# Reordering the software pipeline of the expert loop: expert-weight loads, token gathering, slot lookup and output projection across the five engines

A Trainium2 kernel in raw Bass, reviewed for correctness before it was run.

## The reference

~~~python
import jax, jax.numpy as jnp
from jax import lax
import numpy as np
D_MODEL = 1024
BATCH = 1
SEQ = 256
DEPTH = 1
DEC_BATCH = 8
DEC_SEQ = 1
PAST_LEN = 2048
PAGE_SIZE = 128
POOL_WIDTH = 1024
POOL_WINDOWS = (2, 4, 8, 16)
POOL_GROUPS = len(POOL_WINDOWS)
POOL_GROUP_WIDTH = POOL_WIDTH // POOL_GROUPS
POOL_BUF = max(POOL_WINDOWS) - 1
RET_HEADS = 4
RET_QK_DIM = D_MODEL // RET_HEADS
RET_V_DIM = 2 * D_MODEL // RET_HEADS
RET_QK_WIDTH = RET_HEADS * RET_QK_DIM
RET_V_WIDTH = RET_HEADS * RET_V_DIM
RET_CHUNK = 128
ROPE_BASE = 10000.0
IN_SIZES = (POOL_WIDTH, RET_QK_WIDTH, RET_QK_WIDTH, RET_V_WIDTH, RET_V_WIDTH, D_MODEL, D_MODEL)
IN_WIDTH = sum(IN_SIZES)
IN_SPLITS = tuple(int(s) for s in np.cumsum(IN_SIZES)[:-1])
N_EXPERTS = 32
TOP_K = 4
D_EXPERT = D_MODEL
SWIGLU_LIMIT = 7.0
SWIGLU_ALPHA = 1.702
N_MOD = 6
EPS = 1e-6
kernel_name = "pool_retention_moe_adaln_decode_step"
def rmsnorm(x, g=None):
    xf = x.astype(jnp.float32)
    y = xf * lax.rsqrt(jnp.mean(xf * xf, axis=-1, keepdims=True) + EPS)
    if g is not None:
        y = y * g.astype(jnp.float32)
    return y.astype(x.dtype)
def retention_log_decay():
    return jnp.log(1.0 - jnp.power(2.0, -5.0 - jnp.arange(RET_HEADS, dtype=jnp.float32)))
def rotary(x, pos):
    half = x.shape[-1] // 2
    inv = jnp.power(ROPE_BASE, -jnp.arange(half, dtype=jnp.float32) / half)
    ang = pos.astype(jnp.float32)[:, None] * inv[None, :]
    cos, sin = jnp.cos(ang), jnp.sin(ang)
    x1, x2 = x[..., :half], x[..., half:]
    return jnp.concatenate([x1 * cos - x2 * sin, x2 * cos + x1 * sin], axis=-1)
def pool_mixer(u, buf, pos0, w_pool, pool_scale):
    T = u.shape[1]
    L = POOL_BUF
    ext = jnp.concatenate([buf.astype(jnp.float32), u.astype(jnp.float32)], axis=1)
    cs = jnp.concatenate([jnp.zeros_like(ext[:, :1]), jnp.cumsum(ext, axis=1)], axis=1)
    end = cs[:, L + 1:L + 1 + T]
    pos = pos0 + jnp.arange(T, dtype=jnp.int32)
    outs = []
    for gi, w in enumerate(POOL_WINDOWS):
        sl = slice(gi * POOL_GROUP_WIDTH, (gi + 1) * POOL_GROUP_WIDTH)
        start = cs[:, L + 1 - w:L + 1 - w + T, sl]
        cnt = jnp.minimum(w, pos + 1).astype(jnp.float32)[None, :, None]
        pooled = (end[..., sl] - start) / cnt - ext[:, L:, sl]
        outs.append(jnp.einsum('btc,cd->btd', pooled, w_pool[gi].astype(jnp.float32)))
    y = jnp.concatenate(outs, axis=-1) * pool_scale.astype(jnp.float32)
    new_buf = ext[:, -L:]
    return y.astype(u.dtype), new_buf
def retention_block(q, k, v, S, log_gamma):
    C = q.shape[2]
    i = jnp.arange(C, dtype=jnp.float32)
    diff = i[:, None] - i[None, :]
    lg = log_gamma[:, None, None]
    decay = jnp.where(diff[None] >= 0, jnp.exp(lg * jnp.maximum(diff, 0.0)[None]), 0.0)
    scores = jnp.einsum('bhid,bhjd->bhij', q, k) * decay[None]
    q_dec = q * jnp.exp(log_gamma[:, None] * (i + 1.0)[None])[None, :, :, None]
    o = jnp.einsum('bhij,bhjv->bhiv', scores, v) + jnp.einsum('bhid,bhdv->bhiv', q_dec, S)
    k_dec = k * jnp.exp(log_gamma[:, None] * (C - 1.0 - i)[None])[None, :, :, None]
    S_new = jnp.exp(log_gamma * C)[None, :, None, None] * S + jnp.einsum('bhjd,bhjv->bhdv', k_dec, v)
    return o, S_new
def retention(q, k, v, S0, log_gamma):
    B, H, T, _ = q.shape
    C = RET_CHUNK if T % RET_CHUNK == 0 else T
    NC = T // C
    def to_chunks(a):
        return jnp.moveaxis(a.reshape(B, H, NC, C, a.shape[-1]), 2, 0)
    def step(S, qkv):
        qc, kc, vc = qkv
        o, S = retention_block(qc, kc, vc, S, log_gamma)
        return S, o
    S, o = lax.scan(step, S0, (to_chunks(q), to_chunks(k), to_chunks(v)))
    o = jnp.moveaxis(o, 0, 2).reshape(B, H, T, -1)
    return o, S
def token_mixer(h, pool_buf, ret_state, pos0, w_in, w_pool, pool_scale, w_up_pool, w_up_ret, w_out):
    B, T, _ = h.shape
    proj = h @ w_in
    u, q, k, v, g_ret, g_a, g_b = jnp.split(proj, IN_SPLITS, axis=-1)
    y_a, new_buf = pool_mixer(u, pool_buf, pos0, w_pool, pool_scale)
    pos = pos0 + jnp.arange(T, dtype=jnp.int32)
    def heads(a, d):
        return jnp.transpose(a.astype(jnp.float32).reshape(B, T, RET_HEADS, d), (0, 2, 1, 3))
    qh = rotary(heads(q, RET_QK_DIM), pos)
    kh = rotary(heads(k, RET_QK_DIM), pos) * (RET_QK_DIM ** -0.5)
    vh = heads(v, RET_V_DIM)
    o, S_new = retention(qh, kh, vh, ret_state.astype(jnp.float32), retention_log_decay())
    o = rmsnorm(o)
    o = jnp.transpose(o, (0, 2, 1, 3)).reshape(B, T, RET_V_WIDTH)
    y_b = (jax.nn.silu(g_ret.astype(jnp.float32)) * o).astype(h.dtype)
    merged = jax.nn.sigmoid(g_a) * (y_a @ w_up_pool) + jax.nn.sigmoid(g_b) * (y_b @ w_up_ret)
    return merged @ w_out, new_buf, S_new
def moe(h, w_router, b_router, w_expert_in, b_expert_in, w_expert_out, b_expert_out):
    B, T, D = h.shape
    xf = h.reshape(B * T, D)
    logits = (xf @ w_router + b_router).astype(jnp.float32)
    top_val, top_idx = lax.top_k(logits, TOP_K)
    top_w = jax.nn.softmax(top_val, axis=-1)
    comb = jnp.sum(jax.nn.one_hot(top_idx, N_EXPERTS, dtype=jnp.float32) * top_w[..., None], axis=1)
    y = jnp.zeros((B * T, D), jnp.float32)
    for e in range(N_EXPERTS):
        hh = (xf @ w_expert_in[e] + b_expert_in[e]).astype(jnp.float32)
        gate = jnp.minimum(hh[:, :D_EXPERT], SWIGLU_LIMIT)
        lin = jnp.clip(hh[:, D_EXPERT:], -SWIGLU_LIMIT, SWIGLU_LIMIT)
        act = ((lin + 1.0) * gate * jax.nn.sigmoid(SWIGLU_ALPHA * gate)).astype(h.dtype)
        y = y + comb[:, e:e + 1] * (act @ w_expert_out[e] + b_expert_out[e]).astype(jnp.float32)
    return y.astype(h.dtype).reshape(B, T, D)
def layer(x, c, pool_buf, ret_state, pos0, w_ada, b_ada, norm1_g, w_in, w_pool, pool_scale,
          w_up_pool, w_up_ret, w_out, norm2_g, w_router, b_router,
          w_expert_in, b_expert_in, w_expert_out, b_expert_out):
    mod = jax.nn.silu(c) @ w_ada + b_ada
    sh1, sc1, gt1, sh2, sc2, gt2 = jnp.split(mod[:, None, :], N_MOD, axis=-1)
    h = rmsnorm(x, norm1_g) * (1.0 + sc1) + sh1
    mix, new_buf, new_state = token_mixer(h, pool_buf, ret_state, pos0, w_in, w_pool, pool_scale,
                                          w_up_pool, w_up_ret, w_out)
    x = x + gt1 * mix
    h = rmsnorm(x, norm2_g) * (1.0 + sc2) + sh2
    x = x + gt2 * moe(h, w_router, b_router, w_expert_in, b_expert_in, w_expert_out, b_expert_out)
    return x, new_buf, new_state
def setup_inputs(seed: int = 0) -> dict:
    key = jax.random.key(seed)
    ks = jax.random.split(key, 24)
    f32 = jnp.float32
    D, E, F = D_MODEL, N_EXPERTS, D_EXPERT
    def nrm(k, shape, scale):
        return jax.random.normal(k, shape, f32) * scale
    return {
        "x_prompt": nrm(ks[0], (BATCH, SEQ, D), 1.0),
        "x_sample": nrm(ks[1], (DEC_BATCH, DEC_SEQ, D), 1.0),
        "c_prompt": nrm(ks[2], (BATCH, D), 1.0),
        "c_sample": nrm(ks[3], (DEC_BATCH, D), 1.0),
        "state_pool": nrm(ks[4], (DEPTH, DEC_BATCH, POOL_BUF, POOL_WIDTH), 1.0),
        "state_ret": nrm(ks[5], (DEPTH, DEC_BATCH, RET_HEADS, RET_QK_DIM, RET_V_DIM), 1.0),
        "w_ada": nrm(ks[6], (DEPTH, D, N_MOD * D), 0.5 * D ** -0.5),
        "b_ada": nrm(ks[7], (DEPTH, N_MOD * D), 0.02),
        "norm1_g": 1.0 + nrm(ks[8], (DEPTH, D), 0.1),
        "w_in": nrm(ks[9], (DEPTH, D, IN_WIDTH), D ** -0.5),
        "w_pool": nrm(ks[10], (DEPTH, POOL_GROUPS, POOL_GROUP_WIDTH, POOL_GROUP_WIDTH), POOL_GROUP_WIDTH ** -0.5),
        "pool_scale": 1.0 + nrm(ks[11], (DEPTH, POOL_WIDTH), 0.1),
        "w_up_pool": nrm(ks[12], (DEPTH, POOL_WIDTH, D), POOL_WIDTH ** -0.5),
        "w_up_ret": nrm(ks[13], (DEPTH, RET_V_WIDTH, D), RET_V_WIDTH ** -0.5),
        "w_out": nrm(ks[14], (DEPTH, D, D), D ** -0.5),
        "norm2_g": 1.0 + nrm(ks[15], (DEPTH, D), 0.1),
        "w_router": nrm(ks[16], (DEPTH, D, E), D ** -0.5),
        "b_router": nrm(ks[17], (DEPTH, E), 0.01),
        "w_expert_in": nrm(ks[18], (DEPTH, E, D, 2 * F), D ** -0.5),
        "b_expert_in": nrm(ks[19], (DEPTH, E, 2 * F), 0.01),
        "w_expert_out": nrm(ks[20], (DEPTH, E, F, D), F ** -0.5),
        "b_expert_out": nrm(ks[21], (DEPTH, E, D), 0.01),
        "final_norm_g": 1.0 + nrm(ks[22], (D,), 0.1),
    }
def reference(x_prompt, x_sample, c_prompt, c_sample, state_pool, state_ret,
              w_ada, b_ada, norm1_g, w_in, w_pool, pool_scale, w_up_pool, w_up_ret, w_out,
              norm2_g, w_router, b_router, w_expert_in, b_expert_in, w_expert_out, b_expert_out,
              final_norm_g):
    xp, xs = x_prompt, x_sample
    pool_p, ret_p, pool_s, ret_s = [], [], [], []
    for l in range(DEPTH):
        weights = (w_ada[l], b_ada[l], norm1_g[l], w_in[l], w_pool[l], pool_scale[l],
                   w_up_pool[l], w_up_ret[l], w_out[l], norm2_g[l], w_router[l], b_router[l],
                   w_expert_in[l], b_expert_in[l], w_expert_out[l], b_expert_out[l])
        buf0 = jnp.zeros((xp.shape[0], POOL_BUF, POOL_WIDTH), jnp.float32)
        S0 = jnp.zeros((xp.shape[0], RET_HEADS, RET_QK_DIM, RET_V_DIM), jnp.float32)
        xp, nb_p, ns_p = layer(xp, c_prompt, buf0, S0, 0, *weights)
        xs, nb_s, ns_s = layer(xs, c_sample, state_pool[l], state_ret[l], PAST_LEN, *weights)
        pool_p.append(nb_p.astype(x_prompt.dtype))
        ret_p.append(ns_p.astype(x_prompt.dtype))
        pool_s.append(nb_s.astype(state_pool.dtype))
        ret_s.append(ns_s.astype(state_ret.dtype))
    y_prompt = rmsnorm(xp, final_norm_g)
    y_sample = rmsnorm(xs, final_norm_g)
    new_pool_prompt = jnp.stack(pool_p, axis=0)
    new_ret_prompt = jnp.stack(ret_p, axis=0)
    new_pool_sample = jnp.stack(pool_s, axis=0)
    new_ret_sample = jnp.stack(ret_s, axis=0)
    return (y_prompt, y_sample, new_pool_prompt, new_ret_prompt, new_pool_sample, new_ret_sample)
_drawn_inputs = setup_inputs
def setup_inputs(seed=0):
    import zlib
    import numpy as np
    out = dict(_drawn_inputs(seed))
    spreads = {}
    factors = {'pool_scale': 2.763, 'b_router': 7.716, 'b_expert_in': 29.991, 'b_expert_out': 36.611}
    for name, (base, spread) in spreads.items():
        noise = np.random.default_rng([zlib.crc32(name.encode()), seed]).standard_normal(out[name].shape)
        drawn = base * np.exp(spread * noise) if base else spread * noise
        out[name] = __import__('jax').numpy.asarray(drawn.astype(out[name].dtype))
    for name, factor in factors.items():
        out[name] = (out[name] * factor).astype(out[name].dtype)
    return out
~~~

## The kernel before

This version passed the check below.

Parts that the change does not touch are left out, as marked.

~~~python
from contextlib import ExitStack
import numpy as np
import concourse.bass as bass
from concourse import mybir
F32 = mybir.dt.float32
F32R = mybir.dt.float32r
BF16 = mybir.dt.bfloat16
U32 = mybir.dt.uint32
I32 = mybir.dt.int32
ALU = mybir.AluOpType
ACT = mybir.ActivationFunctionType
AX = mybir.AxisListType.X
P = 128
D = 1024
KC = D // P
TP, TS = 256, 8
T = TP + TS
NB = 1 + TS
COL = 512
HEADS, QK, VD = 4, 256, 512
IN_W = 9 * D
NCH = IN_W // P
U0, Q0, K0, V0, G0, GA0, GB0 = 0, 8, 16, 24, 40, 56, 64
WINDOWS = (2, 4, 8, 16)
BUF = 15
E = 32
TOPK = 4
LIMIT, ALPHA, EPS = 7.0, 1.702, 1e-6
PAST = 2048
GROUP = 32
ADA_CHUNKS = 12
ADA_FIRST = 4
ADA_TURNED = (7, 2, 3)
IN_BLOCKS = IN_W // COL
RING = 3
PAD = 16
EXT = PAD + TP
POOL_GW = D // len(WINDOWS)
SMALL_LOADS = 9
SKIP = 4096.0
SLOTS = 64
ITEMS = E + T * TOPK // SLOTS
SLOT_STEPS = 2
CHUNKS = 6
GAMMA = [float(np.exp(np.log(np.float32(1) - np.float32(2) ** np.float32(-5 - h)))) for h in range(HEADS)]
TILES = [(0, P), (P, P), (TP, TS)]
CONST = {}
# ... lines 48 to 54 left out
CONST_W = _at
def constant_table():
# ... lines 57 to 73 left out
    put("eye8", np.tile(np.eye(TS).reshape(1, -1), (P, 1)))
    put("iota", np.tile(np.arange(P), (P, 1)))
    put("cntinv", np.tile(np.stack([1.0 / np.minimum(w, np.arange(TP) + 1) for w in WINDOWS]).reshape(1, -1), (P, 1)))
    put("selc", np.concatenate([np.eye(NB)[:, :1].repeat(TP, 1), np.eye(NB)[:, 1:]], 1))
    put("tokv", np.arange(P)[:, None] + P * np.arange(4)[None, :])
    put("slot", np.tile(np.arange(P) % SLOTS, (P, 1)))
    put("half", SKIP + (np.arange(P) // SLOTS)[:, None])
    put("eye96", np.tile(np.eye(E), (3, 1)))
    return t
def trunk_kernel(nc, x_prompt, x_sample, c_prompt, c_sample, state_pool, state_ret, w_ada, b_ada, norm1_g, w_in,
# ... lines 84 to 86 left out
    expert_rows = nc.dram_tensor("expert_rows", (T * TOPK, D), F32, kind="Internal").ap()
    ctx = ExitStack()
    with ctx:
# ... lines 90 to 146 left out
        top[0] = work
        moe_ring = list(ring) + [new(f"moe_ring{s}", [P, KC, COL]) for s in range(RING, CHUNKS)]
        moe5_at = top[0] - size([P, KC, COL])
        xg = new("xg", [P, COL])
# ... lines 151 to 163 left out
        slot_u = new("slot_u", [P, 1], U32)
        slots_u = new("slots_u", [P, ITEMS + 1], U32)
        slots_w = new("slots_w", [P, ITEMS + 1])
        routew = new("routew", [P, KC, E])
        rbias = new("rbias", [P, E])
# ... lines 169 to 180 left out
        cum_f = new("cum_f", [P, E])
        cum_i = new("cum_i", [P, E], I32)
        item_e = new("item_e", [P, ITEMS + 1])
        item_live = new("item_live", [P, ITEMS + 1])
        item_base = new("item_base", [P, ITEMS + 1])
        item_i = new("item_i", [P, ITEMS + 1], I32)
        combT = new("combT", [E, T])
        gate_rows = new("gate_rows", [NB, D])
# ... lines 189 to 197 left out
        b_half = at("b_half", [96, 2 * D], rows_at, BF16)
        item_due = at("item_due", [P, ITEMS + 1, E], act_at)
        y_out = [at(f"y_out{t}", [P, D], rows_at + 4096 * t) for t in range(3)]
        y_sq = at("y_sq", [P, D], rows_at + 12288)
        ps = ctx.enter_context(nc.psum_tensor("ps", [P, 8, 512], F32))
# ... lines 203 to 211 left out
        def sem(name):
            return ctx.enter_context(nc.semaphore(name))
# ... lines 214 to 250 left out
        counted, items_summed, xg_taken = sem("counted"), sem("items_summed"), sem("xg_taken")
        moe_loaded = [sem(f"moe_loaded{s}") for s in range(CHUNKS)]
        chunk_used = [sem(f"chunk_used{s}") for s in range(CHUNKS)]
        picked_ready, slots_ready, slots_taken = sem("picked_ready"), sem("slots_ready"), sem("slots_taken")
        bias_sel_ready, xg_ready, xg_turned, xgT_ready = sem("bias_sel_ready"), sem("xg_ready"), sem("xg_turned"), sem("xgT_ready")
        hidden_taken, glu_ready, sig_ready, glu_step, act_ready = sem("hidden_taken"), sem("glu_ready"), sem("sig_ready"), sem("glu_step"), sem("act_ready")
# ... lines 257 to 276 left out
        def _(sp):
# ... lines 278 to 280 left out
            for at_load, (kind, n) in enumerate(order):
                s = at_load % RING
                if at_load >= RING:
                    before, m = order[at_load - RING]
                    if before == "ada":
                        sp.wait_ge(ada_ready, m + 1)
                    else:
# ... lines 288 to 293 left out
                s = b % RING
                if b == 0:
                    sp.wait_ge(ada_ready, ADA_CHUNKS)
                elif b < RING:
                    sp.wait_ge(in_ready[3], IN_BLOCKS - RING + 1 + b)
                else:
                    sp.wait_ge(s_stored[s], 16 * (b // RING))
                    sp.wait_ge(so_done, HEADS * (b - RING + 1))
                sp.dma_start(ring[s][:], state_ret[0, b].rearrange("h (c p) v -> p (h c) v", p=P)).then_inc(loaded[s], 16)
            late = [("pool", w_pool[0].rearrange("g (c p) n -> p (g c) n", p=P))]
            for c in range(2):
                late.append(("up", columns(w_up_pool[0], c)))
                for r in range(2):
                    late.append(("up", columns(w_up_ret[0, r * D:(r + 1) * D], c)))
            late += [("out", columns(w_out[0], c)) for c in range(2)]
            freed = {3: (mix_ready, KC), 4: (up_ready, 4), 5: (up_ready, 4), 6: (up_ready, 4), 7: (up_ready, 8), 8: (up_ready, 8)}
            for j, (kind, src) in enumerate(late):
                n = TS + j
                s = n % RING
                if j < RING:
                    sp.wait_ge(s_stored[s], 16 * (n // RING))
                    sp.wait_ge(so_done, HEADS * (n - RING + 1))
                else:
                    sp.wait_ge(*freed[j])
                dst = ring[s][:]
                if kind == "pool":
                    dst = ring[s][:].rearrange("p k n -> p (k n)")[:, 0:KC * POOL_GW].rearrange("p (k n) -> p k n", n=POOL_GW)
                sp.dma_start(dst, src).then_inc(loaded[s], 16)
            def expert(e, j):
                if j < 4:
                    src = w_expert_in[0, e, 2 * P * j:2 * P * (j + 1)].rearrange("(p a) n -> p (a n)", a=2)
                else:
                    src = w_expert_out[0, e, COL * (j - 4):COL * (j - 3)].rearrange("(p a) n -> p (a n)", a=4)
                sp.dma_start(moe_ring[j][:].rearrange("p k n -> p (k n)"), src).then_inc(moe_loaded[j], 16)
            sp.wait_ge(out_ready, KC)
            sp.wait_ge(x1_ready, KC)
            for j in range(CHUNKS):
                if j == CHUNKS - 1:
                    sp.wait_ge(bias_split, 1)
                expert(0, j)
            sp.wait_ge(routes_ready, 1)
            ends = [sp.value_load(cum_i[0:1, 0:1], min_val=1, max_val=ITEMS)]
            for e in range(1, E + 1):
                if e < E:
                    for j in range(4):
                        sp.wait_ge(chunk_used[j], ends[0])
                        expert(e, j)
                if e >= 2:
                    for j in range(4, CHUNKS):
                        sp.wait_ge(chunk_used[j], ends[1])
                        expert(e - 1, j)
                if e < E:
                    ends = [sp.value_load(cum_i[0:1, e:e + 1], min_val=1, max_val=ITEMS), ends[0]]
            items = sp.value_load(cum_i[0:1, E - 1:E], min_val=E, max_val=ITEMS)
            for j in range(RING):
                sp.wait_ge(chunk_used[j], items)
                sp.sem_inc(sp_pace, 1)
            sp.wait_ge(rows_free, items + 1)
            sp.sem_inc(sp_pace, 1)
            for t, (t0, n) in enumerate(TILES):
                sp.dma_start(ring[t][0:n].rearrange("p k n -> p (k n)"),
                             expert_rows[t0 * TOPK:(t0 + n) * TOPK].rearrange("(p k) n -> p (k n)", k=TOPK)).then_inc(rows_in, 16)
            for t, (t0, n) in enumerate(TILES):
                sp.wait_ge(y_ready, t + 1)
                dst = y_prompt[0, t0:t0 + n] if t < 2 else y_sample[:, 0]
                sp.dma_start(dst, y_out[t][0:n]).then_inc(y_stored, 16)
            sp.wait_ge(y_stored, 48)
            sp.wait_ge(tail_stored, 48)
            for par in range(2):
                sp.wait_ge(state_stored[par], 16 * HEADS)
            for s in range(RING):
                sp.wait_ge(s_stored[s], 16 * len(range(s, TS, RING)))
        @block.tensor
        def _(pe):
            def turn(out, in_):
                return nc.tensor.transpose(out, in_, ident[0:in_.shape[0], 0:in_.shape[0]])
            pe.wait_ge(const_in, 16)
            pe.wait_ge(small_in, 16 * SMALL_LOADS)
            turn(ps[:, 6, 0:72], rows72[:]).then_inc(vec_turned, 1)
            for k in range(KC):
                if k >= 2:
                    pe.wait_ge(x_copied, k - 1)
                for t, (t0, n) in enumerate(TILES):
                    mm = turn(ps[:, k % 2, t0:t0 + n], xtok[0:n, t, k * P:(k + 1) * P])
                mm.then_inc(x_turned, 1)
            for g in range(2):
                for k in range(4):
                    mm = turn(ps[:, 2 + g, k * 120:(k + 1) * 120], spool[:, (4 * g + k) * P:(4 * g + k + 1) * P])
                mm.then_inc(pool_turned, 1)
            pe.wait_ge(c_silu, 1)
            for k in range(KC):
                mm = turn(ps[:, 7, k * NB:(k + 1) * NB], csil[:, k * P:(k + 1) * P])
            mm.then_inc(c_turned, 1)
            def sum_squares(base):
# ... lines 388 to 563 left out
                    t0, n = TILES[t]
                    if g >= 4:
                        pe.wait_ge(copied[g % 2], g // 2 - 1)
                    for k in range(4):
                        mm = turn(ps[0:n, g % 4, k * P:(k + 1) * P], src[:, 4 * half + k, t0:t0 + n])
                    mm.then_inc(turned, 1)
            rows_of(xT, x1_turned, x1_copied)
            pe.wait_ge(h_ready, 2 * (KC + 1))
            pe.wait_ge(route_in, 32)
            for t, (t0, n) in enumerate(TILES):
                for k in range(KC):
                    mm = nc.tensor.matmul(ps[0:n, 4, t * E:(t + 1) * E], h2T[:, k, t0:t0 + n], routew[:, k, :], start=(k == 0), stop=(k == KC - 1))
                mm.then_inc(logit_ready, 1)
            for c in x1_copied:
                pe.wait_ge(c, 3)
            rows_of(h2T, h2_turned, h2_copied)
            for g in range(2):
                pe.wait_ge(x1_ready, KC)
                for k in range(4):
                    mm = turn(ps[0:NB, 6 + g, k * P:(k + 1) * P], modT[:, 40 + 4 * g + k, :])
                mm.then_inc(gates_turned, 1)
            pe.wait_ge(mask_sum, 1)
            for s in range(3):
                mm = nc.tensor.matmul(ps[0:E, 4, 3 * E:3 * E + 1], maskt[:, s, :], ones[:, 0:1], start=(s == 0), stop=(s == 2))
            mm.then_inc(counted, 1)
            for t in range(3):
                for s in range(t + 1):
                    mm = nc.tensor.matmul(ps[:, 5, t * E:(t + 1) * E], const("upper") if s == t else ones, maskt[:, s, :],
                                          start=(s == 0), stop=(s == t))
            mm.then_inc(ranked, 1)
            pe.wait_ge(items_summed, 1)
            nc.tensor.matmul(ps[:, 4, 0:E], item_nb[:], const("upper", E)[:, 0:E], start=True, stop=False)
            nc.tensor.matmul(ps[:, 4, 0:E], item_nb[:], const("ident", E)[:, 0:E], start=False, stop=True).then_inc(counted, 1)
            pe.wait_ge(prep_ready, 3)
            for t, (t0, n) in enumerate(TILES):
                mm = turn(ps[0:E, 6, t0:t0 + n], combt[0:n, t, :])
            mm.then_inc(comb_turned, 1)
            pe.wait_ge(routes_ready, 1)
            for c in h2_copied:
                pe.wait_ge(c, 3)
            items = pe.value_load(cum_i[0:1, E - 1:E], min_val=E, max_val=ITEMS)
            def pick(q, e):
                pe.wait_ge(picked_ready, 3 * q + 3)
                for t, (t0, n) in enumerate(TILES):
                    for g in range(2):
                        mm = nc.tensor.matmul(ps[SLOTS * g:SLOTS * (g + 1), 6, :], picked[0:n, t, 0:SLOTS], rows[0:n, t, g * COL:(g + 1) * COL],
                                              start=(t == 0), stop=(t == 2))
                mm.then_inc(xg_ready, 1)
                for t in range(3):
                    values = slot_v[:, t, 0, :] if e is None else slot_v[:, t, bass.ds(e, 1), :].rearrange("p a b -> p (a b)")
                    mm = nc.tensor.matmul(ps[:, 5, 0:2], picked[:, t, :], values, start=(t == 0), stop=(t == 2))
                mm.then_inc(slots_ready, 1)
            def turn_gathered(q):
                pe.wait_ge(xg_taken, q + 1)
                for c in range(2):
                    for a in range(2):
                        mm = turn(ps[:, 3, (2 * c + a) * P:(2 * c + a + 1) * P], xg[:, 2 * P * c:2 * P * (c + 1)].rearrange("s (p a) -> s a p", a=2)[:, a, :])
                mm.then_inc(xg_turned, 1)
            def side(bank, g):
                return ps[SLOTS * g:SLOTS * (g + 1), bank, :]
            def biases(q):
                pe.wait_ge(bias_sel_ready, q + 1)
                pe.wait_ge(hidden_taken, 2 * q + 2)
                for bank in range(2):
                    for g in range(2):
                        c = 2 * bank + g
                        nc.tensor.matmul(side(bank, g), bias_sel[:], bsplit[:, c * COL:(c + 1) * COL], start=True, stop=False)
            def hidden(j, e):
                pe.wait_ge(moe_loaded[j], e * 16 + 16)
                w = moe_ring[j][:].rearrange("p k n -> p (k n)").rearrange("p (a n) -> p a n", a=2)
                for a in range(2):
                    for bank in range(2):
                        for g in range(2):
                            c = 2 * bank + g
                            mm = nc.tensor.matmul(side(bank, g), xgT[:, 2 * j + a, :], w[:, a, c * COL:(c + 1) * COL],
                                                  start=False, stop=(j == 3 and a == 1))
                mm.then_inc(chunk_used[j], 1)
            def turn_hidden(q):
                pe.wait_ge(act_ready, q + 1)
                for a in range(4):
                    mm = turn(ps[:, 4, a * P:(a + 1) * P], act[:].rearrange("s (p a) -> s a p", a=4)[:, a, :])
                mm.then_inc(act_turned, 1)
            def outward(q, e):
                pe.wait_ge(act_taken, q + 1)
                pe.wait_ge(eo_taken, q + 1)
                for h in range(2):
                    pe.wait_ge(moe_loaded[4 + h], e * 16 + 16)
                    w = moe_ring[4 + h][:].rearrange("p k n -> p (k n)").rearrange("p (a n) -> p a n", a=4)
                    for a in range(4):
                        for g in range(2):
                            mm = nc.tensor.matmul(side(2, g), actT[:, 4 * h + a, :], w[:, a, g * COL:(g + 1) * COL],
                                                  start=(h == 0 and a == 0), stop=(h == 1 and a == 3))
                    mm.then_inc(chunk_used[4 + h], 1)
            pick(0, None)
            turn_gathered(0)
            second = pe.value_load(item_i[0:1, 1:2], min_val=0, max_val=E - 1)
            biases(0)
            pe.wait_ge(xgT_ready, 1)
            hidden(0, 0)
            hidden(1, 0)
            pe.wait_ge(slots_taken, SLOT_STEPS)
            pick(1, second)
            hidden(2, 0)
            turn_gathered(1)
            hidden(3, 0)
            with pe.Fori(1, items) as q:
                before = pe.value_load(item_i[0:1, bass.ds(q - 1, 1)], min_val=0, max_val=E - 1)
                e = pe.value_load(item_i[0:1, bass.ds(q, 1)], min_val=0, max_val=E - 1)
                after = pe.value_load(item_i[0:1, bass.ds(q + 1, 1)], min_val=0, max_val=E - 1)
                biases(q)
                pe.wait_ge(xgT_ready, q + 1)
                hidden(0, e)
                turn_hidden(q - 1)
                hidden(1, e)
                pe.wait_ge(slots_taken, SLOT_STEPS * q + SLOT_STEPS)
                pick(q + 1, after)
                hidden(2, e)
                turn_gathered(q + 1)
                hidden(3, e)
                outward(q - 1, before)
            last = pe.value_load(item_i[0:1, bass.ds(items - 1, 1)], min_val=0, max_val=E - 1)
            turn_hidden(items - 1)
            outward(items - 1, last)
            pe.wait_ge(eo_taken, items + 1)
            pe.wait_ge(small_in, 16 * (SMALL_LOADS + 2))
            for t, (t0, n) in enumerate(TILES):
                b = 4 * (t % 2)
                if t == 2:
                    pe.wait_ge(y_step, 1)
                if t == 1:
                    pe.wait_ge(xgT_ready, items + 1)
                for h in range(2):
                    nc.tensor.matmul(ps[0:n, b + h, :], combT[:, t0:t0 + n], b_out[:, h * COL:(h + 1) * COL], start=True, stop=True)
                    mm = nc.tensor.matmul(ps[0:n, b + 2 + h, :], const("selc", NB)[:, t0:t0 + n], gate_rows[:, h * COL:(h + 1) * COL], start=True, stop=True)
                mm.then_inc(bo_ready, 1)
        @block.scalar
        def _(act_e):
            def load(dst, src):
                act_e.dma_start(dst, src).then_inc(small_in, 16)
            act_e.dma_start(ct[:], consts).then_inc(const_in, 16)
            load(xtok[:, 0:2, :], x_prompt[0].rearrange("(t p) d -> p t d", p=P))
            load(xtok[0:TS, 2, :], x_sample[:, 0])
            load(rows72[0:48], b_ada[0].rearrange("(a p) -> a p", p=P))
            load(rows72[48:56], norm1_g[0].rearrange("(a p) -> a p", p=P))
            load(rows72[56:64], norm2_g[0].rearrange("(a p) -> a p", p=P))
            load(rows72[64:72], pool_scale[0].rearrange("(a p) -> a p", p=P))
            load(crow[0:1], c_prompt)
            load(crow[1:NB], c_sample)
            load(spool[:], state_pool[0].rearrange("b t d -> (b t) d"))
            act_e.wait_ge(small_in, 16 * SMALL_LOADS)
            nc.scalar.activation(csil[:], crow[:], ACT.Silu).then_inc(c_silu, 1)
            for k in range(KC):
                act_e.wait_ge(x_turned, k + 1)
                nc.scalar.copy(xT[:, k, :], ps[:, k % 2, 0:T]).then_inc(x_copied, 1)
            for g in range(2):
                act_e.wait_ge(pool_turned, g + 1)
                for k in range(4):
                    mv = nc.scalar.copy(extS[:, 4 * g + k, :, 0:BUF], ps[:, 2 + g, k * 120:(k + 1) * 120].rearrange("p (b t) -> p b t", t=BUF))
                mv.then_inc(pool_copied, 1)
            def squares(base):
                for k in range(KC):
# ... lines 725 to 739 left out
            with act_e.Fori(0, IN_BLOCKS // RING) as i:
                for s in range(RING):
                    for j in (0, 2):
                        act_e.wait_ge(in_ready[j], i * RING + (s + 1))
                        nc.scalar.copy(projT[:, bass.ds((i * RING + s) * 4 + j, 1), :].rearrange("p a t -> p (a t)"), ps[:, j, 0:T]).then_inc(in_taken[j], 1)
            act_e.wait_ge(pool_done, 1)
            for g in range(12):
# ... lines 747 to 796 left out
            for i in range(3):
                act_e.dma_start(b_full[32 * i:32 * i + 32], b_expert_in[0]).then_inc(bias_in, 16)
            load(b_out[:], b_expert_out[0])
            load(g_final[:], final_norm_g.unsqueeze(0).broadcast_to([P, D]))
            squares(KC)
            def rows_out(dst, turned, copied):
                for g in range(0, 6, 2):
                    t, half = g // 2, g % 2
                    n = TILES[t][1]
                    act_e.wait_ge(turned, g + 1)
                    nc.scalar.copy(dst[0:n, t, half * COL:(half + 1) * COL], ps[0:n, g % 4, :]).then_inc(copied[0], 1)
            rows_out(x1_rows, x1_turned, x1_copied)
            modulate(h2T, scale2, 24, 2)
            act_e.wait_ge(bias_split, 1)
            rows_out(rows, h2_turned, h2_copied)
            for c in h2_copied:
                act_e.wait_ge(c, 3)
            for t, (t0, n) in enumerate(TILES):
                act_e.wait_ge(exp_in, t + 1)
                nc.scalar.activation(wk[0:n, 0:TOPK], top8[0:n, 0:TOPK], ACT.Exp, bias=small[0:n, 0:1], accum_out=small[0:n, 1:2]).then_inc(exp_out, 1)
            for g in range(2):
                act_e.wait_ge(gates_turned, g + 1)
                nc.scalar.copy(gate_rows[:, g * COL:(g + 1) * COL], ps[0:NB, 6 + g, :]).then_inc(prep_ready, 1)
            act_e.sem_inc(eo_taken, 1)
            act_e.wait_ge(routes_ready, 1)
            items = act_e.value_load(cum_i[0:1, E - 1:E], min_val=E, max_val=ITEMS)
            def take_gathered(q):
                act_e.wait_ge(xg_turned, q + 1)
                nc.scalar.copy(xgT[:].rearrange("p (g k) s -> p k g s", g=2), ps[:, 3, :].rearrange("p (k g s) -> p k g s", k=4, g=2)).then_inc(xgT_ready, 1)
            def squash(q):
                act_e.wait_ge(glu_ready, q + 1)
                nc.scalar.activation(glu_s[:], glu_g[:], ACT.Sigmoid, scale=ALPHA).then_inc(sig_ready, 1)
            def take_hidden(q):
                act_e.wait_ge(act_turned, q + 1)
                nc.scalar.copy(actT[:].rearrange("p (g a) s -> p a g s", g=2), ps[:, 4, :].rearrange("p (a g s) -> p a g s", a=4, g=2)).then_inc(act_taken, 1)
            def take_outward(q):
                act_e.wait_ge(chunk_used[5], q + 1)
                act_e.wait_ge(rows_free, q + 1)
                act_e.wait_ge(slots_taken, SLOT_STEPS * q + SLOT_STEPS)
                nc.scalar.activation(ostage[:], ps[:, 2, :], ACT.Copy, scale=slots_w[:, bass.ds(q, 1)]).then_inc(eo_taken, 1)
            take_gathered(0)
            act_e.wait_ge(chunk_used[3], 1)
            take_gathered(1)
            squash(0)
            with act_e.Fori(1, items) as q:
                take_hidden(q - 1)
                act_e.wait_ge(chunk_used[3], q + 1)
                take_gathered(q + 1)
                squash(q)
                take_outward(q - 1)
            take_hidden(items - 1)
            take_outward(items - 1)
            for t, (t0, n) in enumerate(TILES):
                act_e.wait_ge(y_sumsq, 2 * t + 1)
                nc.scalar.activation(y_sq[0:n], y_out[t][0:n], ACT.Square, accum_out=small[0:n, 2:3]).then_inc(y_std, 1)
                act_e.wait_ge(y_sumsq, 2 * t + 2)
                nc.scalar.activation(small[0:n, 3:4], small[0:n, 3:4], ACT.Sqrt).then_inc(y_std, 1)
        @block.vector
        def _(dve):
            done = [0]
            def step(ins):
                done[0] += 1
                ins.then_inc(dve_step, 1)
                dve.wait_ge(dve_step, done[0])
            tt, ts, stt, cp = nc.vector.tensor_tensor, nc.vector.tensor_scalar, nc.vector.scalar_tensor_tensor, nc.vector.tensor_copy
            dve.wait_ge(vec_turned, 1)
            cp(vecT[:], ps[:, 6, 0:72]).then_inc(vec_copied, 1)
            dve.wait_ge(c_turned, 1)
            nc.vector.memset(cT[:], 0.0).then_inc(c_cleared, 1)
            dve.wait_ge(c_cleared, 1)
            cp(cT[:, :, 0:NB], ps[:, 7, 0:KC * NB].rearrange("p (k n) -> p k n", n=NB)).then_inc(c_copied, 1)
            def norm(h, base):
                dve.wait_ge(sq_summed, base + KC)
                ts(rstd[:], ps[:, 6, 0:T], 1.0 / D, EPS, ALU.mult, ALU.add).then_inc(var_ready, 1)
                dve.wait_ge(std_ready, base // KC + 1)
                step(nc.vector.reciprocal(rstd[:], rstd[:]))
                step(tt(h[:], xT[:], over(rstd[:], KC), ALU.mult))
            def modulate_samples(h, scale, shift0):
                step(tt(h[:, :, TP:T], h[:, :, TP:T], scale[:, :, 1:NB], ALU.mult))
                tt(h[:, :, TP:T], h[:, :, TP:T], modT[:, shift0:shift0 + KC, 1:NB], ALU.add).then_inc(h_ready, 1)
            dve.wait_ge(pool_turned, 2)
            dve.wait_ge(x_copied, KC)
            norm(hT, 0)
            dve.wait_ge(vec_copied, 1)
            def stage_rows(b, ready):
                dve.wait_ge(ada_ready, ready)
                cp(mod_stage[b][:], ps[:, 4 + b, :]).then_inc(ada_staged, 1)
            def take_columns(b):
                dve.wait_ge(ada_turned, b + 1)
                tt(modT[:, 16 * b:16 * b + 16, :].rearrange("p (g j) n -> p g j n", j=4),
                   ps[:, ADA_TURNED[b], :].rearrange("p (j g n) -> p g j n", j=4, g=4)[:, :, :, 0:NB],
# ... lines 888 to 897 left out
            with dve.Fori(0, IN_BLOCKS // RING) as i:
                for s in range(RING):
                    for j in (1, 3):
                        dve.wait_ge(in_ready[j], i * RING + (s + 1))
                        cp(projT[:, bass.ds((i * RING + s) * 4 + j, 1), :].rearrange("p a t -> p (a t)"), ps[:, j, 0:T]).then_inc(in_taken[j], 1)
            for j in range(4):
                dve.wait_ge(in_taken[j], IN_BLOCKS + 1)
# ... lines 905 to 1050 left out
                step(tt(slot_v[:, t, :, 0], kt[:, t], maskt[:, t], ALU.mult))
                step(cp(slot_v[:, t, :, 1], combt[:, t]))
            dve.wait_ge(counted, 2)
            step(cp(cum_f[:], ps[:, 4, 0:E]))
            step(cp(cum_i[:], cum_f[:]))
            order = const("iota")[:, 0:ITEMS + 1]
            step(tt(item_due[:], each(order, E), over(cum_f[:], ITEMS + 1), ALU.is_ge))
            step(nc.vector.tensor_reduce(item_e[:], item_due[:], AX, ALU.add))
            step(tt(item_due[:], item_due[:], over(cum_f[:], ITEMS + 1), ALU.mult))
            step(nc.vector.tensor_reduce(item_base[:], item_due[:], AX, ALU.max))
            step(ts(item_live[:], item_e[:], float(E), None, ALU.is_lt))
            step(tt(item_base[:], order, item_base[:], ALU.subtract))
            step(stt(item_base[:], item_base[:], float(SLOTS), item_live[:], ALU.mult, ALU.mult))
            step(tt(item_e[:], item_e[:], item_live[:], ALU.mult))
            step(cp(item_i[:], item_e[:]))
            dve.wait_ge(prep_ready, 3)
            dve.wait_ge(comb_turned, 1)
            step(cp(combT[:], ps[0:E, 6, 0:T]))
            dve.sem_inc(hidden_taken, 2)
            dve.sem_inc(routes_ready, 1)
            items = dve.value_load(cum_i[0:1, E - 1:E], min_val=E, max_val=ITEMS)
            def choose(q, e):
                at_q = slice(0, 1) if e is None else bass.ds(q, 1)
                at_e = slice(0, 1) if e is None else bass.ds(e, 1)
                for t in range(3):
                    ts(picked[:, t, :], const("slot"), item_base[:, at_q], rankm[:, t, at_e], ALU.add, ALU.is_equal).then_inc(picked_ready, 1)
            def take_slots(q, at_q):
                dve.wait_ge(slots_ready, q + 1)
                ts(slots_u[:, at_q], ps[:, 5, 0:1], const("half"), None, ALU.add).then_inc(slots_taken, 1)
                cp(slots_w[:, at_q], ps[:, 5, 1:2]).then_inc(slots_taken, 1)
            def take_gathered(q):
                dve.wait_ge(xg_ready, q + 1)
                cp(xg[:], ps[:, 6, :]).then_inc(xg_taken, 1)
            choose(0, None)
            take_gathered(0)
            take_slots(0, slice(0, 1))
            with dve.Fori(0, items) as q:
                after = dve.value_load(item_i[0:1, bass.ds(q + 1, 1)], min_val=0, max_val=E - 1)
                dve.wait_ge(slots_ready, q + 1)
                choose(q + 1, after)
                take_gathered(q + 1)
                take_slots(q + 1, bass.ds(q + 1, 1))
                dve.wait_ge(chunk_used[3], q + 1)
                ts(glu_g[:], ps[:, 0, :], LIMIT, None, ALU.min).then_inc(glu_ready, 1)
                ts(glu_l[:], ps[:, 1, :], LIMIT, -LIMIT, ALU.min, ALU.max).then_inc(glu_step, 1)
                dve.wait_ge(glu_ready, q + 1)
                dve.sem_inc(hidden_taken, 1)
                dve.wait_ge(glu_step, 2 * q + 1)
                dve.sem_inc(hidden_taken, 1)
                stt(glu_l[:], glu_l[:], 1.0, glu_g[:], ALU.add, ALU.mult).then_inc(glu_step, 1)
                dve.wait_ge(glu_step, 2 * q + 2)
                dve.wait_ge(sig_ready, q + 1)
                tt(act[:], glu_l[:], glu_s[:], ALU.mult).then_inc(act_ready, 1)
            for j in range(CHUNKS):
                dve.wait_ge(chunk_used[j], items)
            dve.wait_ge(rows_free, items + 1)
            dve.wait_ge(small_in, 16 * (SMALL_LOADS + 2))
            dve.wait_ge(rows_in, 48)
            for t, (t0, n) in enumerate(TILES):
                y = y_out[t][0:n]
                r4 = ring[t][0:n].rearrange("p k n -> p (k n)")
                step(tt(y, r4[:, 0:D], r4[:, D:2 * D], ALU.add))
                step(tt(y, y, r4[:, 2 * D:3 * D], ALU.add))
                step(tt(y, y, r4[:, 3 * D:4 * D], ALU.add))
                dve.wait_ge(bo_ready, t + 1)
                b = 4 * (t % 2)
                flat = ps[0:n, b:b + 4, :].rearrange("p b n -> p (b n)")
                step(tt(y, y, flat[:, 0:D], ALU.add))
                step(tt(y, y, flat[:, D:2 * D], ALU.mult))
                if t == 0:
                    dve.sem_inc(y_step, 1)
                step(tt(y, y, x1_rows[0:n, t, :], ALU.add))
                dve.sem_inc(y_sumsq, 1)
                dve.wait_ge(y_std, 2 * t + 1)
                step(ts(small[0:n, 3:4], small[0:n, 2:3], 1.0 / D, EPS, ALU.mult, ALU.add))
                dve.sem_inc(y_sumsq, 1)
                dve.wait_ge(y_std, 2 * t + 2)
                step(nc.vector.reciprocal(small[0:n, 3:4], small[0:n, 3:4]))
                step(stt(y, y, small[0:n, 3:4], g_final[0:n], ALU.mult, ALU.mult))
                dve.sem_inc(y_ready, 1)
        @block.gpsimd
        def _(pool):
            done = [0]
            def step(ins):
                done[0] += 1
                ins.then_inc(pool_step, 1)
                pool.wait_ge(pool_step, done[0])
            tt, ts, cp = nc.gpsimd.tensor_tensor, nc.gpsimd.tensor_scalar, nc.gpsimd.tensor_copy
            pool.wait_ge(h_ready, KC + 1)
            step(nc.gpsimd.memset(ext[:, :, 0:PAD], 0.0))
            for j in range(4):
                pool.wait_ge(in_taken[j], 3)
            step(cp(ext[:, :, PAD:EXT], projT[:, U0:U0 + KC, 0:TP]))
            step(cp(u_tail[:], projT[:, U0:U0 + KC, T - BUF - TS:T]))
            step(cp(extS[:, :, :, BUF], projT[:, U0:U0 + KC, TP:T]))
# ... lines 1146 to 1162 left out
            pool.wait_ge(routes_ready, 1)
            items = pool.value_load(cum_i[0:1, E - 1:E], min_val=E, max_val=ITEMS)
            out_halves = expert_rows.rearrange("t (h n) -> (t h) n", h=2)
            def bias_column(e):
                column = const("eye96", 96)[:, 0:1] if e is None else const("eye96", 96)[:, bass.ds(e, 1)]
                cp(bias_sel[:], column.broadcast_to([96, SLOTS])).then_inc(bias_sel_ready, 1)
            def scatter(q):
                pool.wait_ge(eo_taken, q + 2)
                pool.sem_inc(pool_pace, 1)
                cp(slot_u[:], slots_u[:, bass.ds(q, 1)]).then_inc(slot_u_ready, 1)
                pool.wait_ge(slot_u_ready, q + 1)
                pool.sem_inc(pool_pace, 1)
                pool.indirect_dma_start(out=out_halves, out_offset=bass.IndirectOffsetOnAxis(ap=slot_u[:, 0:1], axis=0),
                                        in_=ostage[:], in_offset=None,
                                        bounds_check=2 * T * TOPK - 1, oob_is_err=False).then_inc(eo_stored, 16)
                pool.wait_ge(eo_stored, q * 16 + 16)
                pool.sem_inc(rows_free, 1)
            bias_column(None)
            second = pool.value_load(item_i[0:1, 1:2], min_val=0, max_val=E - 1)
            pool.wait_ge(chunk_used[0], 1)
            pool.sem_inc(pool_pace, 1)
            bias_column(second)
            with pool.Fori(1, items) as q:
                after = pool.value_load(item_i[0:1, bass.ds(q + 1, 1)], min_val=0, max_val=E - 1)
                pool.wait_ge(chunk_used[0], q + 1)
                pool.sem_inc(pool_pace, 1)
                bias_column(after)
                scatter(q - 1)
            scatter(items - 1)
_INS = ["x_prompt", "x_sample", "c_prompt", "c_sample", "state_pool", "state_ret", "w_ada", "b_ada", "norm1_g", "w_in",
        "w_pool", "pool_scale", "w_up_pool", "w_up_ret", "w_out", "norm2_g", "w_router", "b_router", "w_expert_in",
        "b_expert_in", "w_expert_out", "b_expert_out", "final_norm_g"]
_OUTS = [(1, TP, D), (TS, 1, D), (1, 1, BUF, D), (1, 1, HEADS, QK, VD), (1, TS, BUF, D), (1, TS, HEADS, QK, VD)]
def kernel(**inputs):
# ... lines 1197 to 1202 left out
    for name, a in [(n, inputs[n]) for n in _INS] + [("consts", constant_table())]:
        a = _np.ascontiguousarray(a)
        arrays[f"in_{name}_dram"] = a
        args.append(nc.dram_tensor(f"in_{name}_dram", a.shape, _mybir.dt.from_np(a.dtype), kind="ExternalInput").ap())
    for i, shape in enumerate(_OUTS):
        args.append(nc.dram_tensor(f"out_{i}_dram", shape, F32, kind="ExternalOutput").ap())
# ... lines 1209 to 1212 left out
~~~

## The change

The change shortens the critical path of the mixture-of-experts item loop. The token gather is split from the slot lookup. The previous item's output projection moves ahead of the last two hidden chunks, so ScalarE and GpSimd can start on its result earlier. VectorE reads the slot numbers only after it has produced the activation, and ScalarE evacuates the output and runs the sigmoid before it takes the next gathered tokens. Because the projection now finishes early in the trip, the weight queue can load all six chunks of one expert in order.

~~~diff
--- before.py
+++ after.py
@@ -331,20 +331,13 @@
                 if j == CHUNKS - 1:
                     sp.wait_ge(bias_split, 1)
                 expert(0, j)
             sp.wait_ge(routes_ready, 1)
-            ends = [sp.value_load(cum_i[0:1, 0:1], min_val=1, max_val=ITEMS)]
-            for e in range(1, E + 1):
-                if e < E:
-                    for j in range(4):
-                        sp.wait_ge(chunk_used[j], ends[0])
-                        expert(e, j)
-                if e >= 2:
-                    for j in range(4, CHUNKS):
-                        sp.wait_ge(chunk_used[j], ends[1])
-                        expert(e - 1, j)
-                if e < E:
-                    ends = [sp.value_load(cum_i[0:1, e:e + 1], min_val=1, max_val=ITEMS), ends[0]]
+            for e in range(1, E):
+                due = sp.value_load(cum_i[0:1, e - 1:e], min_val=1, max_val=ITEMS)
+                for j in range(CHUNKS):
+                    sp.wait_ge(chunk_used[j], due)
+                    expert(e, j)
             items = sp.value_load(cum_i[0:1, E - 1:E], min_val=E, max_val=ITEMS)
             for j in range(RING):
                 sp.wait_ge(chunk_used[j], items)
                 sp.sem_inc(sp_pace, 1)
@@ -601,15 +594,17 @@
             pe.wait_ge(routes_ready, 1)
             for c in h2_copied:
                 pe.wait_ge(c, 3)
             items = pe.value_load(cum_i[0:1, E - 1:E], min_val=E, max_val=ITEMS)
-            def pick(q, e):
+            def gather(q):
                 pe.wait_ge(picked_ready, 3 * q + 3)
                 for t, (t0, n) in enumerate(TILES):
                     for g in range(2):
                         mm = nc.tensor.matmul(ps[SLOTS * g:SLOTS * (g + 1), 6, :], picked[0:n, t, 0:SLOTS], rows[0:n, t, g * COL:(g + 1) * COL],
                                               start=(t == 0), stop=(t == 2))
                 mm.then_inc(xg_ready, 1)
+            def pick(q, e):
+                pe.wait_ge(picked_ready, 3 * q + 3)
                 for t in range(3):
                     values = slot_v[:, t, 0, :] if e is None else slot_v[:, t, bass.ds(e, 1), :].rearrange("p a b -> p (a b)")
                     mm = nc.tensor.matmul(ps[:, 5, 0:2], picked[:, t, :], values, start=(t == 0), stop=(t == 2))
                 mm.then_inc(slots_ready, 1)
@@ -653,20 +648,22 @@
                         for g in range(2):
                             mm = nc.tensor.matmul(side(2, g), actT[:, 4 * h + a, :], w[:, a, g * COL:(g + 1) * COL],
                                                   start=(h == 0 and a == 0), stop=(h == 1 and a == 3))
                     mm.then_inc(chunk_used[4 + h], 1)
+            gather(0)
             pick(0, None)
             turn_gathered(0)
             second = pe.value_load(item_i[0:1, 1:2], min_val=0, max_val=E - 1)
             biases(0)
             pe.wait_ge(xgT_ready, 1)
             hidden(0, 0)
             hidden(1, 0)
+            gather(1)
+            hidden(2, 0)
+            hidden(3, 0)
+            turn_gathered(1)
             pe.wait_ge(slots_taken, SLOT_STEPS)
             pick(1, second)
-            hidden(2, 0)
-            turn_gathered(1)
-            hidden(3, 0)
             with pe.Fori(1, items) as q:
                 before = pe.value_load(item_i[0:1, bass.ds(q - 1, 1)], min_val=0, max_val=E - 1)
                 e = pe.value_load(item_i[0:1, bass.ds(q, 1)], min_val=0, max_val=E - 1)
                 after = pe.value_load(item_i[0:1, bass.ds(q + 1, 1)], min_val=0, max_val=E - 1)
@@ -674,14 +671,15 @@
                 pe.wait_ge(xgT_ready, q + 1)
                 hidden(0, e)
                 turn_hidden(q - 1)
                 hidden(1, e)
+                outward(q - 1, before)
+                gather(q + 1)
+                hidden(2, e)
+                hidden(3, e)
+                turn_gathered(q + 1)
                 pe.wait_ge(slots_taken, SLOT_STEPS * q + SLOT_STEPS)
                 pick(q + 1, after)
-                hidden(2, e)
-                turn_gathered(q + 1)
-                hidden(3, e)
-                outward(q - 1, before)
             last = pe.value_load(item_i[0:1, bass.ds(items - 1, 1)], min_val=0, max_val=E - 1)
             turn_hidden(items - 1)
             outward(items - 1, last)
             pe.wait_ge(eo_taken, items + 1)
@@ -834,17 +832,17 @@
                 act_e.wait_ge(rows_free, q + 1)
                 act_e.wait_ge(slots_taken, SLOT_STEPS * q + SLOT_STEPS)
                 nc.scalar.activation(ostage[:], ps[:, 2, :], ACT.Copy, scale=slots_w[:, bass.ds(q, 1)]).then_inc(eo_taken, 1)
             take_gathered(0)
+            squash(0)
             act_e.wait_ge(chunk_used[3], 1)
             take_gathered(1)
-            squash(0)
             with act_e.Fori(1, items) as q:
                 take_hidden(q - 1)
+                take_outward(q - 1)
+                squash(q)
                 act_e.wait_ge(chunk_used[3], q + 1)
                 take_gathered(q + 1)
-                squash(q)
-                take_outward(q - 1)
             take_hidden(items - 1)
             take_outward(items - 1)
             for t, (t0, n) in enumerate(TILES):
                 act_e.wait_ge(y_sumsq, 2 * t + 1)
@@ -1088,9 +1086,8 @@
                 after = dve.value_load(item_i[0:1, bass.ds(q + 1, 1)], min_val=0, max_val=E - 1)
                 dve.wait_ge(slots_ready, q + 1)
                 choose(q + 1, after)
                 take_gathered(q + 1)
-                take_slots(q + 1, bass.ds(q + 1, 1))
                 dve.wait_ge(chunk_used[3], q + 1)
                 ts(glu_g[:], ps[:, 0, :], LIMIT, None, ALU.min).then_inc(glu_ready, 1)
                 ts(glu_l[:], ps[:, 1, :], LIMIT, -LIMIT, ALU.min, ALU.max).then_inc(glu_step, 1)
                 dve.wait_ge(glu_ready, q + 1)
@@ -1100,8 +1097,9 @@
                 stt(glu_l[:], glu_l[:], 1.0, glu_g[:], ALU.add, ALU.mult).then_inc(glu_step, 1)
                 dve.wait_ge(glu_step, 2 * q + 2)
                 dve.wait_ge(sig_ready, q + 1)
                 tt(act[:], glu_l[:], glu_s[:], ALU.mult).then_inc(act_ready, 1)
+                take_slots(q + 1, bass.ds(q + 1, 1))
             for j in range(CHUNKS):
                 dve.wait_ge(chunk_used[j], items)
             dve.wait_ge(rows_free, items + 1)
             dve.wait_ge(small_in, 16 * (SMALL_LOADS + 2))
~~~

## The check

The check is the build for the chip, then a run in the instruction-level simulator with its race detector on. The run must end, and the outputs must be finite and agree with the reference within bounds. The ways it can end:

A. it passes
B. a data race: two accesses to the same memory (SBUF, PSUM or DRAM) that nothing orders, a PSUM bank conflict among them
C. a semaphore race: a wait that different increments can meet, or an increment or clear that is not ordered with a wait and can change what the wait sees
D. deadlock or hang: instructions wait on each other for ever, whether the build finds the cycle, the simulator stops, or the run times out
E. NaN or inf turns up in an output or on the way
F. wrong values: finite, but they differ from the reference by more than the check allows
G. a read of memory that was never written or still holds another tile's data, or an access out of bounds
H. the build refuses the kernel: no space, an operand or instruction that the hardware rules do not allow, or a check of the builder such as low-precision accumulation
I. the chip stops the program with an error

## The review, before the run

**SP loads.** Expert `e` now loads chunks 0..5 in turn, each after `sp.wait_ge(chunk_used[j], due)` with `due = cum[e-1]`. Chunks 0..3 are released by trip `due-1`. Chunks 4 and 5 are released by `outward(due-1)` in trip `due`. Before that point the trip needs only `hidden(0,e)` and `hidden(1,e)`, whose chunks are already queued, so there is no cycle. The counts 16e+16 still match one load per expert.

**Liveness of trip q.**
- `gather(q+1)` needs `choose(q+1)`, which VectorE issues after finishing trip q-1. That trip needs only `pick(q)` and `squash(q-1)`, and both precede.
- `squash(q)` needs `hidden(3)`, and `take_outward(q-1)` needs the earlier `outward(q-1)`.
- `turn_gathered(q+1)` needs `xg_taken` q+2, from `take_gathered(q+1)`, which waits on `gather(q+1)`.
- `take_slots(q+1)` needs `pick(q+1)`, the last work of PE's trip. No cycle found.

**Buffers in the steady state.**
- `xg` and bank 6: `turn_gathered(q)` waits for `xg_taken` before `gather(q+1)` rewrites the bank. `xg_ready` of `gather(q+1)` follows the transposes that read `xg`. Safe.
- `picked`: rewritten after `slots_ready` q+1, which covers `pick(q)` and the earlier `gather(q)`. Safe.
- Bank 3 and `xgT`: PE waits for `xgT_ready` q+1, and ScalarE waits for `chunk_used[3]` q+1. Safe.
- Bank 4 and `actT`: `act_taken` guards the bank, and `chunk_used[5]` inside `take_outward(q-1)` guards the rewrite of `actT`. Safe.
- Bank 2 and `ostage`: `eo_taken` q+1 and `rows_free` q+1. Safe.
- `glu_s` and `act`: `take_hidden(q-1)` still precedes `squash(q)` on ScalarE. Safe.
- Banks 0 and 1: `hidden_taken` reaches 2q+4 after trip q, as `biases(q+1)` asks. Safe.
- Bank 5 inside the loop: `slots_taken` 2q+2 before `pick(q+1)`. Safe.
- `bias_sel`: unchanged, behind `chunk_used[0]`.

**Drain of the loop: the place of least trust.** The final bias pass reuses every bank. For `t == 1`, `b = 4`, so `ps[0:n, b + h, :]` with h = 1 writes all of bank 5 on 128 partitions. The last reader of that bank is `take_slots(items)` on VectorE, which reads `ps[:, 5, 0:1]` and `ps[:, 5, 1:2]`.

Before the change, `take_slots` ran ahead of `tt(act[:], ...).then_inc(act_ready, 1)`. PE's `turn_hidden(items - 1)` waits for `act_ready` to reach `items`, and that covered the read.

Now `take_slots` follows that increment, so `act_ready` no longer covers it. The remaining candidates fail too:
- `pe.wait_ge(eo_taken, items + 1)` comes from `take_outward(items-1)`, which needs `slots_taken` of only 2·items.
- `pe.wait_ge(xgT_ready, items + 1)` goes back through `xg_taken` to `take_gathered(items)`, earlier in the same VectorE trip.
- PE's own last `slots_taken` wait, at q = items-1, is also 2·items.
- `y_step` is waited for only at t = 2, after the write.

With items = 40, the last `take_slots` raises `slots_taken` from 80 to 82, and nothing waits for more than 80. The two VectorE reads and the TensorE write of bank 5 are unordered.

In practice VectorE probably reads first, because PE must still transpose, project and wait for ScalarE. That is timing, not a dependency. The Trainium skill's PSUM page asks for semaphore guards per bank and quadrant, and describes a TensorE write against a VectorE read there as a collision. An ordering-based detector should report this pair.

**Other tail banks.** Banks 0 and 1 are covered by `act_ready`, bank 2 by `eo_taken`. Bank 3 is covered because `take_gathered(items)` precedes `take_outward(items-1)`, bank 4 by `act_taken`, bank 6 by `xg_taken`.

**Numerics, shapes, semaphores.** The arithmetic and access patterns are the same. Each moved semaphore keeps a single incrementing engine in the code shown.

Chances: A 0.12, B 0.78, C 0.03, D 0.03, E 0.005, F 0.015, G 0.01, H 0.005, I 0.005.

Forecast: B

## The result

The version failed with a data race.

~~~text
PsumBankConflict: PSUM bank conflict (core 0): PE WRITE(ps) and the earlier DVE READ(ps) both use PSUM bank 5, partitions 0-31, and nothing orders them: the earlier instruction is DVE instruction #654 and engine PE is only synchronized with DVE instructions through #652. Two engines may not access one 2048-byte PSUM bank within the same 32-partition quadrant at the same time, reads included and whether or not their bytes overlap (here partitions 0-127 on DVE and 0-127 on PE): the bank is one single-ported RAM per partition and the hardware does not arbitrate. On trn2 the NEFF runs to completion and NRT reports TRAINIUM_NC_ERROR_TYPE_PSUM_COLLISION (NRT_EXEC_COMPLETED_WITH_ERR, code 1004), a colliding read can return corrupted data and a colliding Activation or DVE write is mostly dropped; measured for every pairing of a PE write, an Activation read or write and a DVE read or write in one block, clean across quadrants and across banks. Order the two with a semaphore wait, or put them on different banks. (neuron-cc's scheduler fences such pairs, in a pass concourse does not run; Tile serializes the accesses to each PSUM bank.)
Prior Instruction I-4275 : DVE TensorCopy out=[dt.float32@slots_w_108_set:R[DVE_tmp_4276][[49, 128], [1, 1]]] in=[dt.float32@ps_set+2561:[[4096, 128], [1, 1]]]  update:S[slots_taken]++1
Current Instruction I-2964 :  PE Matmult out=[dt.float32@ps_set+2560:[[4096, 128], [1, 512]]] in=[dt.float32@b_out_131_set+512:[[1024, 32], [1, 512]], dt.float32@combT_129_set+128:[[264, 32], [1, 128]]] start_tensor_calc=True stop_tensor_calc=True tile_size=(32, 128) tile_position=(0, 0) 
~~~

## The repair

A later version passed the same check. Against the failing version:

~~~diff
--- before.py
+++ after.py
@@ -677,18 +677,19 @@
                 hidden(2, e)
                 hidden(3, e)
                 turn_gathered(q + 1)
                 pe.wait_ge(slots_taken, SLOT_STEPS * q + SLOT_STEPS)
                 pick(q + 1, after)
             last = pe.value_load(item_i[0:1, bass.ds(items - 1, 1)], min_val=0, max_val=E - 1)
             turn_hidden(items - 1)
             outward(items - 1, last)
             pe.wait_ge(eo_taken, items + 1)
+            pe.wait_ge(slots_taken, SLOT_STEPS * items + SLOT_STEPS)
             pe.wait_ge(small_in, 16 * (SMALL_LOADS + 2))
             for t, (t0, n) in enumerate(TILES):
                 b = 4 * (t % 2)
                 if t == 2:
                     pe.wait_ge(y_step, 1)
                 if t == 1:
                     pe.wait_ge(xgT_ready, items + 1)
                 for h in range(2):
                     nc.tensor.matmul(ps[0:n, b + h, :], combT[:, t0:t0 + n], b_out[:, h * COL:(h + 1) * COL], start=True, stop=True)
~~~

## Why

**The fault.** The change moves `take_slots(q + 1, bass.ds(q + 1, 1))` on VectorE from before the GLU work to after `tt(act[:], glu_l[:], glu_s[:], ALU.mult).then_inc(act_ready, 1)`. `take_slots` reads PSUM bank 5 twice, as `ps[:, 5, 0:1]` and `ps[:, 5, 1:2]`. The final bias pass on TensorE writes the same bank, and after the move nothing orders the last of these reads before that write.

**The writer.** In the final pass `b = 4 * (t % 2)`, so `t == 1` gives b = 4. The first matmul of the inner loop writes `ps[0:n, b + h, :]`, which for h = 1 is bank 5. The tool's operands agree:
- The output is at `ps_set+2560`, and 2560 / 512 = 5.
- `b_out_131_set+512` is the second half of the columns, so h = 1.
- `combT_129_set+128` is t0 = 128, so t = 1.

**The reader.** The tool names a TensorCopy from `ps_set+2561` into `slots_w`. That is `cp(slots_w[:, at_q], ps[:, 5, 1:2])`, the second read of `take_slots`. It is DVE instruction #654, and PE is synchronized only through #652. This fits an ordering that ends at the activation, with both reads of the last `take_slots` after it.

**How the order was lost.** `turn_hidden(items - 1)` waits for `act_ready` to reach `items`, which the last VectorE trip produces. In the old order the last `take_slots` stood earlier in that trip, so this wait covered its reads. In the new order they come after the increment.

No other TensorE wait reaches them:
- `pe.wait_ge(eo_taken, items + 1)` goes back to `take_outward(items - 1)`, which waits for `slots_taken` of 2(items - 1) + 2 = 2·items.
- TensorE's own last `slots_taken` wait, in trip q = items - 1, is also 2·items.
- `pe.wait_ge(xgT_ready, items + 1)` goes back to `take_gathered(items)`, which stands before the GLU work.

`take_slots(0)` raises `slots_taken` to 2, and each of the `items` VectorE trips adds 2. The final value is 2·items + 2, so the last two increments had no TensorE wait behind them. Inside the loop the pair is safe, because each trip's `pick(q + 1, after)` waits for the reads of the previous slots. Only the reuse of the bank after the loop was open.

**The repair.** The only changed line is `pe.wait_ge(slots_taken, SLOT_STEPS * items + SLOT_STEPS)`, placed before the final pass. Its target is 2·items + 2, the exact final count. Both reads carry a `slots_taken` increment, so the wait covers both.

This is a real cure: TensorE cannot start the bias matmuls until VectorE has finished the last slot reads of bank 5. It adds no cycle. In TensorE's order `pick(items, ...)`, which raises `slots_ready` to items + 1, stands before the new wait, and the last `take_slots` asks for exactly that value.

The rest of the change is untouched by the repair: the SP load order, the split of `gather` from `pick`, the earlier `outward` and the ScalarE order. The later version passed with all of it, so none of it breaks this check.

**What is not settled.** No run shows whether the two accesses overlap in time on hardware. Moving `take_slots` back before the activation should also restore the order, but that variant of this version was not run.

## On a chip

It can do harm: the Trainium skill's PSUM page says a TensorE write at the same time as a VectorE read in the same bank and quadrant raises a collision error with status 1004, and the read may return wrong data. By the printed code the values read here go to column `items` of `slots_u` and `slots_w`, which no later trip uses, so the likely harm is the error status and not a wrong output. Whether the two really meet depends on timing, which nothing shown measures.

## The review in hindsight

The forecast was right, down to the bank, the loop tail and the pair of instructions. The deciding step was to leave the steady state and ask, for each bank of the loop that the final bias pass reuses, which wait covers its last reader. For bank 5 the review saw that `take_slots` "follows that increment, so `act_ready` no longer covers it". It then checked the other TensorE waits that might have covered the read (`eo_taken`, `xgT_ready`, `slots_taken`, `y_step`), with the `slots_taken` count going from 80 to 82 for 40 items.

One thing that bears on a chip was left out. The review did not note that the last `take_slots` fills column `items`, which the printed code never reads again. That does not alter the forecast, but it bears on what the race would do on a chip.

## What to carry to other kernels

When an instruction moves past a semaphore increment on its own engine, list every wait on that increment, because some may have ordered the moved instruction only by its place in program order. Check the code after the loop separately: a bank that is guarded inside the loop by the next trip's wait has no such wait after the last trip. Compare a semaphore's final count with the highest value anyone waits for; increments that nobody waits for can mark accesses whose order before the bank's next use has to come from something else, as it did here from the wait on `act_ready` before the change, so find what gives that order. Guard PSUM by bank and quadrant, since disjoint columns, or a value that is never used, can still collide.
